# A change to a kernel

A Trainium2 kernel in Tile. Each change is traced through the code before it is run; then its result is given, and at the end why.

## The inputs

From the reference program:

~~~python
D_MODEL = 1024
BATCH = 1
SEQ = 2048
DEPTH = 1
DEC_BATCH = 8
DEC_SEQ = 8
PAST_LEN = 4096
PAGE_SIZE = 128
ATT_HEADS = 8
ATT_KV_HEADS = 2
ATT_GROUP = ATT_HEADS // ATT_KV_HEADS
ATT_HEAD_DIM = 64
ATT_WIDTH = ATT_HEADS * ATT_HEAD_DIM
KV_WIDTH = ATT_KV_HEADS * ATT_HEAD_DIM
WINDOW = 128
ATT_BLOCK = 128
ROPE_THETA = 10000.0
GLA_HEADS = 4
GLA_WIDTH = D_MODEL // 2
GLA_DV = GLA_WIDTH // GLA_HEADS
GLA_KEY_WIDTH = GLA_WIDTH // 2
GLA_DK = GLA_KEY_WIDTH // GLA_HEADS
GLA_GATE_RANK = 16
GLA_GATE_TAU = 16.0
GLA_CHUNK = 16
EPS = 1e-6
NEG = -1e30
IN_COLS = 2 * ATT_WIDTH + 2 * KV_WIDTH + 2 * GLA_KEY_WIDTH + 2 * GLA_WIDTH + GLA_GATE_RANK + 2 * D_MODEL
kernel_name = "hybrid_swa_sink_gla_parallel_adaln_step"
_drawn_inputs = setup_inputs
def setup_inputs(seed: int = 0) -> dict:
    key = jax.random.key(seed)
    ks = jax.random.split(key, 24)
    f32 = jnp.float32
    win = min(WINDOW, PAST_LEN)
    def nrm(k, shape, s=1.0):
        return jax.random.normal(k, shape, f32) * s
    return {
        'x_prompt': nrm(ks[0], (BATCH, SEQ, D_MODEL)),
        'x_sample': nrm(ks[1], (DEC_BATCH, DEC_SEQ, D_MODEL)),
        'cache_win_k': nrm(ks[2], (DEPTH, DEC_BATCH, win, ATT_KV_HEADS, ATT_HEAD_DIM)),
        'cache_win_v': nrm(ks[3], (DEPTH, DEC_BATCH, win, ATT_KV_HEADS, ATT_HEAD_DIM)),
        'state_gla': nrm(ks[4], (DEPTH, DEC_BATCH, GLA_HEADS, GLA_DK, GLA_DV)),
        'c_prompt': nrm(ks[5], (BATCH, D_MODEL)),
        'c_sample': nrm(ks[6], (DEC_BATCH, D_MODEL)),
        'norm_g': 1.0 + nrm(ks[7], (DEPTH, D_MODEL), 0.02),
        'w_ada': nrm(ks[8], (DEPTH, D_MODEL, 3 * D_MODEL), D_MODEL ** -0.5),
        'b_ada': nrm(ks[9], (DEPTH, 3 * D_MODEL), 0.02),
        'w_in': nrm(ks[10], (DEPTH, D_MODEL, IN_COLS), D_MODEL ** -0.5),
        'q_norm_g': 1.0 + nrm(ks[11], (DEPTH, ATT_HEAD_DIM), 0.02),
        'k_norm_g': 1.0 + nrm(ks[12], (DEPTH, ATT_HEAD_DIM), 0.02),
        'attn_sinks': nrm(ks[13], (DEPTH, ATT_HEADS), 0.5),
        'w_gla_gate': nrm(ks[14], (DEPTH, GLA_GATE_RANK, GLA_KEY_WIDTH), GLA_GATE_RANK ** -0.5),
        'b_gla_gate': nrm(ks[15], (DEPTH, GLA_KEY_WIDTH), 0.02),
        'gla_norm_g': 1.0 + nrm(ks[16], (DEPTH, GLA_DV), 0.02),
        'w_branch_att': nrm(ks[17], (DEPTH, ATT_WIDTH, D_MODEL), ATT_WIDTH ** -0.5),
        'w_branch_gla': nrm(ks[18], (DEPTH, GLA_WIDTH, D_MODEL), GLA_WIDTH ** -0.5),
        'w_out': nrm(ks[19], (DEPTH, D_MODEL, D_MODEL), D_MODEL ** -0.5),
    }
def setup_inputs(seed=0):
    import zlib
    import numpy as np
    out = dict(_drawn_inputs(seed))
    spreads = {}
    factors = {'q_norm_g': 200.0,
     'k_norm_g': 26.575,
     'attn_sinks': 200.0,
     'b_gla_gate': 4.985,
     'gla_norm_g': 61.586}
    for name, (base, spread) in spreads.items():
        noise = np.random.default_rng([zlib.crc32(name.encode()), seed]).standard_normal(out[name].shape)
        drawn = base * np.exp(spread * noise) if base else spread * noise
        out[name] = __import__('jax').numpy.asarray(drawn.astype(out[name].dtype))
    for name, factor in factors.items():
        out[name] = (out[name] * factor).astype(out[name].dtype)
    return out
~~~

## The kernel

This version passes the check below. Parts that the changes do not touch are left out, as marked.

~~~python
from contextlib import ExitStack
import numpy as np
import concourse.bass as bass
import concourse.tile as tile
from concourse import mybir
F32 = mybir.dt.float32
F32R = mybir.dt.float32r
I32 = mybir.dt.int32
AF = mybir.ActivationFunctionType
ALU = mybir.AluOpType
AX = mybir.AxisListType
PSUM = bass.MemoryType.PSUM
DRAM = bass.MemoryType.DRAM
P = 128
D = 1024
NC = 8
NPT = 16
ST = 64
EPS = 1e-6
NEG = -1e30
NQK = 640
NA1 = 784
def f(ap):
    return ap.bitcast(F32)
class K:
    def __init__(self, tc, ins, outs):
        self.tc = tc
        self.nc = tc.nc
        self.i = ins
        self.o = outs
def mm3(nc, out, lh, rh, first, last):
    (l0, l1), (r0, r1) = lh, rh
    nc.tensor.matmul(out, l0, r0, start=first, stop=False)
    nc.tensor.matmul(out, l0, r1, start=False, stop=False)
    nc.tensor.matmul(out, l1, r0, start=False, stop=last)
def prologue(k, cp):
    nc, I = k.nc, k.i
    k.cT = cp.tile([P, NC, 32], F32, tag="cT", name="cT")
    nc.sync.dma_start(k.cT, I["cT"])
    k.ident = cp.tile([P, P], F32, tag="ident", name="ident")
    nc.sync.dma_start(k.ident, I["ident"])
    k.bT = cp.tile([P, 2, NC], F32, tag="bT", name="bT")
    nc.sync.dma_start(k.bT, I["b_adaT"])
    k.sel9 = cp.tile([P, 9], F32, tag="sel9", name="sel9")
    nc.sync.dma_start(k.sel9, I["sel9"])
    k.ng = cp.tile([P, NC], F32, tag="ng", name="ng")
    nc.sync.dma_start(k.ng, I["norm_gT"])
    k.mhalf = cp.tile([P, 16], F32, tag="mhalf", name="mhalf")
    nc.gpsimd.memset(k.mhalf, -0.5)
    k.A = cp.tile([P, NC, 9], F32, tag="A", name="A")
    k.B = cp.tile([P, NC, 9], F32, tag="B", name="B")
    e = cp.tile([P, NC, 32], F32, tag="e", name="e")
# ... lines 53 to 56 left out
def c_rows(k, sp, pp, w, name):
    nc = k.nc
    n = int(np.prod(w[0].shape[1:]))
    ps = pp.tile([P, 512], F32, tag="pt", name=name)
    for d in range(NC):
        r = slice(d % 4 * 32, d % 4 * 32 + 32)
        nc.tensor.matmul(ps[r, :n], k.cT[:, d, :], w[d], start=(d < 4), stop=(d >= 4),
                         tile_position=(0, r.start), skip_group_check=True)
    m = sp.tile([P, 512], F32, tag="crows", name="s" + name, bufs=2)
    nc.vector.tensor_copy(m[:, :n], ps[:, :n])
    return m
def modulation(k, sp, pp, midway):
    nc = k.nc
    w = [sp.tile([P, NC, 2, P], F32, tag=f"wada{j}", name=f"wada{j}") for j in range(NC)]
    w1 = [sp.tile([P, NA1], F32, tag=f"w1_{j}", name=f"w1_{j}") for j in range(NC)]
    for j in range(NC):
        if j == NC // 2:
            midway()
        nc.sync.dma_start(w[j], k.i["w_ada"][j])
        nc.sync.dma_start(w1[j], k.i["w_a1"][:, j, :])
    m = [None] * NC
    for j in range(NC + 1):
        if j < NC:
            m[j] = c_rows(k, sp, pp, [w[j][:, d] for d in range(NC)], f"mod{j}")
        if j > 0:
            d = j - 1
            ps = pp.tile([P, 2, 9], F32, tag="pt", name=f"modT{d}")
            for u in range(2):
                nc.tensor.matmul(ps[:, u, :], m[d][:, u * P:(u + 1) * P], k.sel9, start=True, stop=True)
            nc.vector.tensor_scalar(k.B[:, d, :], ps[:, 0, :], k.bT[:, 0, d:d + 1], None, op0=ALU.add)
            nc.vector.tensor_scalar(k.A[:, d, :], ps[:, 1, :], k.bT[:, 1, d:d + 1], 1.0, op0=ALU.add, op1=ALU.add)
            nc.vector.tensor_scalar(k.A[:, d, :], k.A[:, d, :], k.ng[:, d:d + 1], None, op0=ALU.mult)
            yield d, w1[d]
def rstd_small(k, pool, ssq, T, n, name, tag):
    nc = k.nc
    w = ssq.shape[-1]
    r = pool.tile([P, w], F32, tag=tag, name=name, bufs=4)
    nc.gpsimd.tensor_scalar(r[:T], ssq[:T], 1.0 / n, EPS, op0=ALU.mult, op1=ALU.add)
    nc.gpsimd.tensor_tensor(r[:T], r[:T], k.mhalf[:T, :w], op=ALU.pow)
    return r
def phase_a1(k, cp, dp):
    tc, nc, I, O = k.tc, k.nc, k.i, k.o
    k.h_dram = {}
    k.oa_dram = {}
    with ExitStack() as es:
        wp = es.enter_context(tc.tile_pool(name="a1w", bufs=1))
        xp = es.enter_context(tc.tile_pool(name="a1x", bufs=2))
        ps_f = es.enter_context(tc.tile_pool(name="a1pf", bufs=1, space=PSUM))
        ps_d = es.enter_context(tc.tile_pool(name="a1pd", bufs=2, space=PSUM))
        ps_s = es.enter_context(tc.tile_pool(name="a1ps", bufs=2, space=PSUM))
        ps_o = es.enter_context(tc.tile_pool(name="a1po", bufs=1, space=PSUM))
        ps_t = es.enter_context(tc.tile_pool(name="a1pt", bufs=2, space=PSUM))
        whi = wp.tile([P, NC, NA1], F32R, tag="whi", name="whi")
        wlo = wp.tile([P, NC, NA1], F32R, tag="wlo", name="wlo")
        cw = es.enter_context(tc.tile_pool(name="a1c", bufs=1))
        ctx = {}
        def load(i):
            T = P if i < NPT else ST
            c = ctx[i] = {"T": T}
            c["x"] = xp.tile([P, D], F32, tag="x", name=f"x{i}", bufs=3)
            nc.sync.dma_start(c["x"][:T], I["x_prompt"][i * P:(i + 1) * P, :] if i < NPT else I["x_sample"])
        load(k.tiles[0])
        load(k.tiles[1])
        with tc.tile_pool(name="a1m", bufs=1) as mp:
            for d, w in modulation(k, mp, ps_t, lambda: load(k.tiles[2])):
                nc.scalar.copy(whi[:, d, :], w)
                nc.vector.tensor_tensor(wlo[:, d, :], w, f(whi[:, d, :]), op=ALU.subtract)
        sp = es.enter_context(tc.tile_pool(name="a1s", bufs=2, reuse_waits="tile"))
        trig = cw.tile([P, 17, 2, 64], F32, tag="trig", name="trig")
        nc.sync.dma_start(trig, I["trig"])
        gq = cw.tile([P, 2, 2, 64], F32, tag="gq", name="gq")
        nc.sync.dma_start(gq, I["qk_g"])
        ck = es.enter_context(tc.tile_pool(name="a1k", bufs=1))
        sink = ck.tile([P, 8], F32, tag="sink", name="sink")
        nc.sync.dma_start(sink, I["sinks"])
        nc.gpsimd.tensor_scalar(sink, sink, 8.0, None, op0=ALU.mult)
        band = ck.tile([P, 2, P], F32, tag="band", name="band")
        nc.sync.dma_start(band, I["band"])
        band2 = ck.tile([P, 2, P], F32, tag="band2", name="band2")
        nc.sync.dma_start(band2[:, 0, :], I["band"][:, 1, :])
        nc.sync.dma_start(band2[:, 1, :], I["band"][:, 0, :])
        kThi = ck.tile([P, 3, P], F32R, tag="kThi", name="kThi")
        kTlo = ck.tile([P, 3, P], F32R, tag="kTlo", name="kTlo")
        def front(i):
            c = ctx[i]
            T, x = c["T"], c["x"]
            early = i in k.tiles[:2]
            xn = xp.tile([P, D], F32, tag="xh", name=f"xn{i}", bufs=4)
            ssq = xp.tile([P, 1], F32, tag="ssq", name=f"ssq{i}")
            nc.scalar.activation(xn[:T], x[:T], AF.Square, accum_out=ssq[:T])
            rs = rstd_small(k, xp, ssq, T, D, f"rs{i}", "rs")
            nc.gpsimd.tensor_scalar(xn[:T], x[:T], rs[:T, 0:1], 1.0, op0=ALU.mult, op1=ALU.mult)
            h = xp.tile([P, NC, P], F32, tag="xh", name=f"h{i}", bufs=4)
            for g in range(2):
                pt = ps_f.tile([P, 4, P], F32, tag="pf", name=f"pt{i}_{g}")
                for j in range(4):
                    d = g * 4 + j
                    nc.tensor.transpose(pt[:, j, :T], xn[:T, d * P:(d + 1) * P], k.ident[:T, :T])
                if early:
                    nc.vector.tensor_copy(h[:, g * 4:g * 4 + 4, :], pt)
                elif i < NPT:
                    for j in range(4):
                        d = g * 4 + j
                        nc.scalar.activation(h[:, d, :], pt[:, j, :], AF.Identity,
                                             bias=k.B[:, d, 0:1], scale=k.A[:, d, 0:1])
                else:
                    hv = h[:, g * 4:g * 4 + 4, :T].rearrange("p d (b t) -> p d b t", b=8)
                    Ab = k.A[:, g * 4:g * 4 + 4, 1:9].unsqueeze(3).to_broadcast((P, 4, 8, 8))
                    Bb = k.B[:, g * 4:g * 4 + 4, 1:9].unsqueeze(3).to_broadcast((P, 4, 8, 8))
                    nc.vector.tensor_tensor(hv, pt[:, :, :T].rearrange("p d (b t) -> p d b t", b=8), Ab, op=ALU.mult)
                    nc.vector.tensor_tensor(hv, hv, Bb, op=ALU.add)
            hs = xp.tile([P, 2, NC, P], F32R, tag="hs", name=f"hs{i}")
            for d in range(NC if early else 1):
                ds = slice(d, d + 1) if early else slice(0, NC)
                if early:
                    nc.scalar.activation(h[:, d, :], h[:, d, :], AF.Identity, bias=k.B[:, d, 0:1], scale=k.A[:, d, 0:1])
                nc.vector.tensor_copy(hs[:, 0, ds, :T], h[:, ds, :T])
                nc.vector.tensor_tensor(hs[:, 1, ds, :T], h[:, ds, :T], f(hs[:, 0, ds, :T]), op=ALU.subtract)
            hd = dp.tile([P, 2, NC, T], F32R, tag=f"hd{i}", name=f"hd{i}")
            nc.sync.dma_start(f(hd), f(hs[:, :, :, :T]))
            k.h_dram[i] = hd
            c["hs"] = hs
        def dense(i):
            c = ctx[i]
            T, hs = c["T"], c["hs"]
            raw = sp.tile([P, NA1], F32, tag="raw", name=f"raw{i}", bufs=2)
            rg = ((0, 512), (512, NA1))
            early = k.tiles.index(i)
            pool, tag = (ps_s, "sc") if early == 1 else (ps_d, "pd")
            pd = [pool.tile([P, 512], F32, tag=tag, name=f"pd{i}_{lo}") for lo, _ in rg]
            steps = [(d, u) for u in range(2) for d in range(NC)]
            if early < 2:
                steps.sort()
            for d, u in steps:
                lo, hi = rg[u]
                for n, (a, b) in enumerate(((0, 0), (0, 1), (1, 0))):
                    nc.tensor.matmul(pd[u][:T, :hi - lo], hs[:, a, d, :T], (whi, wlo)[b][:, d, lo:hi],
                                     start=(d == 0 and n == 0), stop=(d == NC - 1 and n == 2))
            for u, (lo, hi) in enumerate(rg):
                nc.scalar.copy(raw[:T, lo:hi], pd[u][:T, :hi - lo])
            c["raw"] = raw
        def rope(i):
            c = ctx[i]
            T, raw = c["T"], c["raw"]
            sq = sp.tile([P, NQK], F32, tag="sq", name=f"sq{i}", bufs=1)
            nc.scalar.activation(sq[:T], raw[:T, 0:NQK], AF.Square)
            ss = sp.tile([P, 10], F32, tag="ss", name=f"ss{i}")
            nc.vector.reduce_sum(ss[:T], sq[:T].rearrange("p (h d) -> p h d", d=64), axis=AX.X)
            rq = rstd_small(k, sp, ss, T, 64, f"rq{i}", "rq")
            qk = raw[:, 0:NQK].rearrange("p (h d) -> p h d", d=64)
            n0 = 8 if i < NPT else 0
            nc.vector.tensor_tensor(qk[:T, n0:10], qk[:T, n0:10],
                                    rq[:T, n0:10].unsqueeze(2).to_broadcast((T, 10 - n0, 64)), op=ALU.mult)
            v = sp.tile([P, P], F32, tag="v", name=f"v{i}", bufs=6)
            nc.scalar.copy(v[:T], raw[:T, NQK:NQK + P])
            nc.scalar.copy(k.lr[:T, i, 0:16], raw[:T, NQK + P:NA1])
            tab = sp.tile([P, 2, 2, 64], F32, tag="tab", name=f"tab{i}")
            for u in range(2):
                nc.gpsimd.tensor_tensor(tab[:T, u], trig[:T, i], gq[:T, u], op=ALU.mult)
            r1 = sp.tile([P, 10, 64], F32, tag="r1", name=f"r1{i}")
            r2 = sp.tile([P, 10, 64], F32, tag="r2", name=f"r2{i}")
# ... lines 218 to 225 left out
            rq_ = sp.tile([P, 4, 2, 64], F32, tag="rq_", name=f"rq_{i}", bufs=3)
            rk = sp.tile([P, 2, 64], F32, tag="rk", name=f"rk{i}", bufs=3)
# ... lines 228 to 234 left out
        def split_t(i, c, pt, dst_hi, dst_lo, src):
            nc.scalar.copy(dst_hi, src)
            nc.vector.tensor_tensor(dst_lo, src, f(dst_hi), op=ALU.subtract)
        def softmax(i, sm, mx, n, sk, w, rq):
            nm = sp.tile([P, n], F32, tag="nm", name=f"nm{i}")
            es_ = sp.tile([P, n], F32, tag="es", name=f"es{i}")
            dn = sp.tile([P, n], F32, tag="dn", name=f"dn{i}")
            if rq is not None:
                nc.vector.tensor_tensor(mx, mx, rq, op=ALU.mult)
                rs = sp.tile([P, n], F32, tag="rs8", name=f"rs8{i}")
# ... lines 245 to 257 left out
        def attna(i):
# ... lines 259 to 261 left out
            pq = ps_s.tile([P, 4, P], F32, tag="sc", name=f"pq{i}")
            for j in range(4):
                nc.tensor.transpose(pq[:, j, :], q[:, j].rearrange("p a d -> p (a d)"), k.ident)
            qT = sp.tile([P, 2, 4, P], F32R, tag="qT", name=f"qT{i}")
            split_t(i, c, pq, qT[:, 0], qT[:, 1], pq)
            pk = ps_s.tile([P, 4, P], F32, tag="sc", name=f"pk{i}")
# ... lines 268 to 277 left out
            sm = sp.tile([P, 8, 2 * P], F32, tag="sm", name=f"sm{i}", bufs=3)
            mx = sp.tile([P, 8], F32, tag="mx", name=f"mx{i}")
            for g in range(2):
                scs = [ps_s.tile([P, 2, 2 * P], F32, tag="sc", name=f"sc{i}_{g}_{u}") for u in range(2)]
# ... lines 282 to 295 left out
        def attnb(i):
            c, cprev = ctx[i], ctx.get(i - 1)
            sm, order = c["sm"], c["order"]
            nk = len(order)
            po = ps_o.tile([P, 4, P], F32, tag="po", name=f"po{i}")
            pT = sp.tile([P, 2, 8, P], F32, tag="pT", name=f"pT{i}", bufs=1)
            for n, s in enumerate(order):
                for g in range(2):
                    pt = ps_t.tile([P, 4, P], F32, tag="pt", name=f"pp{i}_{n}_{g}")
                    for j in range(4):
                        nc.tensor.transpose(pt[:, j, :], sm[:, g * 4 + j, n * P:(n + 1) * P], k.ident)
                    (nc.scalar.copy if g else nc.vector.tensor_copy)(pT[:, n, g * 4:g * 4 + 4, :], pt)
            for n, s in enumerate(order):
                vv = (cprev if s == 0 else c)["v"]
                for kv in range(2):
                    nc.tensor.matmul(po[kv * 64:kv * 64 + 64], vv[:, kv * 64:kv * 64 + 64], pT[:, n, kv * 4:kv * 4 + 4, :],
                                     start=(n == 0), stop=(n == nk - 1), skip_group_check=True)
            oT = sp.tile([P, 4, P], F32, tag="oT", name=f"oT{i}")
            nc.scalar.copy(oT, po)
            od = dp.tile([P, 4, P], F32, tag=f"od{i}", name=f"od{i}")
            nc.sync.dma_start(od, oT)
            k.oa_dram[i] = od
        def attn_sample():
# ... lines 319 to 321 left out
            W = P + ST
# ... lines 323 to 327 left out
            pq = ps_t.tile([P, 4, P], F32, tag="pt", name="spq")
            for g in range(4):
                nc.tensor.transpose(pq[:, g, :T], q[:T, g].rearrange("p a d -> p (a d)"), k.ident[:T, :T])
            qT = sp.tile([P, 8, 4, 8], F32, tag="sqT", name="sqT", bufs=1)
            nc.scalar.copy(qT, pq[:, :, :T].rearrange("p g (b t) -> p b g t", b=8))
            kvc = sp.tile([P, 2, 8, P], F32, tag="sm", name="skvc", bufs=3)
# ... lines 334 to 336 left out
            msk = sp.tile([P, 2, W], F32, tag="smk", name="smk", bufs=1)
            nc.sync.dma_start(msk, I["smask"])
            ssk = sp.tile([P, 2, 2], F32, tag="ssk", name="ssk", bufs=1)
            nc.sync.dma_start(ssk, I["ssinks"])
            nc.gpsimd.tensor_scalar(ssk, ssk, 8.0, None, op0=ALU.mult)
            kT = sp.tile([P, 8, W], F32, tag="skT", name="skT", bufs=1)
            for g in range(2):
                pt = ps_t.tile([P, 4, P], F32, tag="pt", name=f"spk{g}")
# ... lines 345 to 347 left out
            pt = ps_t.tile([P, 4, P], F32, tag="pt", name="spkn")
            nc.tensor.transpose(pt[:, 0, :T], kk[:T].rearrange("p a d -> p (a d)"), k.ident[:T, :T])
            nc.vector.tensor_copy(kT[:, :, P:W], pt[:, 0:1, :T].to_broadcast((P, 8, T)))
            sm = sp.tile([P, 4, W], F32, tag="sm", name="ssm", bufs=3)
            mx = sp.tile([P, 4], F32, tag="mx", name="smx")
            for bg in range(2):
                for kv in range(2):
                    sc = ps_s.tile([P, 2, 2 * P], F32, tag="sc", name=f"ssc{bg}_{kv}")
# ... lines 356 to 367 left out
            pT = sp.tile([P, 2, 4, P], F32, tag="pT", name="spT", bufs=1)
            pt = ps_t.tile([P, 4, P], F32, tag="pt", name="spp0")
# ... lines 370 to 372 left out
            pt = ps_t.tile([P, 4, P], F32, tag="pt", name="spp1")
# ... lines 374 to 376 left out
            po = ps_o.tile([P, 4, P], F32, tag="po", name="spo")
            for kv in range(2):
                rows = slice(kv * 64, kv * 64 + 64)
                for bg in range(2):
                    pv = pT[:, :, bg * 2 + kv, :].rearrange("p s (b g t) -> p s b g t", b=4, g=4)
                    ov = po[rows, :, bg * 32:bg * 32 + 32].rearrange("p g (b t) -> p b g t", b=4)
                    nc.tensor.matmul(ov, v[:ST, rows], pv[:ST, 1], start=True, stop=False, skip_group_check=True)
                    for bl in range(4):
                        nc.tensor.matmul(ov[:, bl], vc[:, bg * 4 + bl, rows], pv[:, 0, bl],
                                         start=False, stop=(bl == 3), skip_group_check=True)
            oT = sp.tile([P, 4, ST], F32, tag="oT", name="soT")
            nc.scalar.copy(oT, po[:, :, :ST])
            od = dp.tile([P, 4, ST], F32, tag="od_s", name="od_s")
            nc.sync.dma_start(od, oT)
            k.oa_dram[i] = od
        def a(i):
            attna(i) if i < NPT else attn_sample()
        def b(i):
            if i < NPT:
                attnb(i)
        def gate(i):
            if i == k.tiles[0]:
                gate_rows(k, xp, sp, ps_t, dp)
        pipeline(k.tiles, ((front, 1), (a, 4), (b, 5), (load, 0), (rope, 3), (dense, 2), (gate, 5)), skip=(load, 3))
def pipeline(items, stages, skip=(None, 0)):
    for n in range(len(items) + max(lag for _, lag in stages)):
        for fn, lag in stages:
            if (skip[1] if fn is skip[0] else 0) <= n - lag < len(items):
                fn(items[n - lag])
def phase_a2(k, cp, dp):
    tc, nc, I, O = k.tc, k.nc, k.i, k.o
    k.og_dram = {}
    with ExitStack() as es:
        wp = es.enter_context(tc.tile_pool(name="a2w", bufs=1, reuse_waits="tile"))
        ps = lambda name, bufs: es.enter_context(tc.tile_pool(name=name, bufs=bufs, space=PSUM, reuse_waits="tile"))
        ps_z, ps_d, ps_e, ps_t, ps_o, ps_l = ps("a2pz", 1), ps("a2pd", 2), ps("a2pe", 1), ps("a2pt", 1), ps("a2po", 1), ps("a2pl", 2)
        whi = wp.tile([P, NC, 1024], F32R, tag="whi", name="w2hi")
        wlo = wp.tile([P, NC, 1024], F32R, tag="wlo", name="w2lo")
        wg = wp.tile([17, 256], F32, tag="wg", name="wg")
        nc.sync.dma_start(wg, I["w_gate"])
        gg = wp.tile([P, 1], F32, tag="gg", name="gg")
# ... lines 418 to 420 left out
        def consts(T, m0, key):
            g = G()
            g.ms = [m0 >> n for n in range(m0.bit_length())]
            g.L, g.T, g.H = len(g.ms), T, T // 2
            W = (g.L + 1) * T
            raw = mp.tile([P, W + T], F32, tag="mraw" + key, name="mraw" + key)
            nc.sync.dma_start(raw[:T], I["sum" + key])
            sm = wp.tile([P, W + T], F32R, tag="sum" + key, name="sum" + key)
            nc.scalar.copy(sm[:T], raw[:T])
            g.M, g.dec = sm[:, :W], sm[:, W:W + T]
            return g
        def buffers(g, key):
            T = g.T
            g.mask = cw.tile([P, g.L, g.H], I32, tag="mask" + key, name="mask" + key)
            nc.sync.dma_start(g.mask[:T], I["mask" + key])
            g.nb = 2 if T == P else 1
            g.AT, g.Q, g.QB = [], [], []
            for u in range(g.nb):
                at = cw.tile([P, 4, T], F32, tag=f"AT{key}{u}", name=f"AT{key}{u}")
                nc.gpsimd.memset(at, 0.0)
                q = cw.tile([P, 2, g.L, 2, g.H], F32, tag=f"Q{key}{u}", name=f"Q{key}{u}")
                nc.gpsimd.memset(q, 0.0)
                if T == P:
                    qb = cw.tile([P, 2, 2, T], F32, tag=f"QB{u}", name=f"QB{u}")
                    nc.gpsimd.memset(qb, 0.0)
                    g.QB.append(qb)
                g.AT.append(at)
                g.Q.append(q)
        with tc.tile_pool(name="a2m", bufs=1, reuse_waits="tile") as mp:
            gp, gs = consts(P, 64, "p"), consts(ST, 4, "s")
            for d in range(NC):
                w = mp.tile([P, 1024], F32, tag=f"w2_{d}", name=f"w2_{d}")
                nc.sync.dma_start(w, I["w_a2"][:, d, :])
                nc.scalar.copy(whi[:, d, :], w)
                nc.vector.tensor_tensor(wlo[:, d, :], w, f(whi[:, d, :]), op=ALU.subtract)
        cw = es.enter_context(tc.tile_pool(name="a2c", bufs=1, reuse_waits="tile"))
        buffers(gp, "p")
        buffers(gs, "s")
        sp = es.enter_context(tc.tile_pool(name="a2s", bufs=2, reuse_waits="tile"))
        st = {}
        ctx = {}
        def load(i):
            T = P if i < NPT else ST
            c = ctx[i] = {"T": T, "g": gp if i < NPT else gs}
            c["hs"] = sp.tile([P, 2, NC, P], F32R, tag="hs", name=f"g_hs{i}", bufs=3)
            nc.sync.dma_start(f(c["hs"][:, :, :, :T]), f(k.h_dram[i]))
        def decay(i):
            c = ctx[i]
            T = c["T"]
            pz = ps_z.tile([P, 512], F32, tag="z", name=f"g_lr{i}")
            nc.tensor.transpose(pz[:17, :T], k.lr[:T, i, :], k.ident[:T, :T])
            lrT = sp.tile([17, P], F32, tag="lrT", name=f"lrT{i}")
            nc.scalar.copy(lrT[:, :T], pz[:17, :T])
            pz = ps_z.tile([P, 512], F32, tag="z", name=f"g_z{i}")
            nc.tensor.matmul(pz[:T, :256], lrT[:, :T], wg, start=True, stop=True)
            az = sp.tile([P, 256], F32, tag="az", name=f"az{i}")
            nc.scalar.activation(az[:T], pz[:T, :256], AF.Abs)
            nc.scalar.activation(az[:T], az[:T], AF.Exp, scale=-1.0)
            nc.scalar.activation(az[:T], az[:T], AF.Ln, bias=1.0)
            nc.vector.scalar_tensor_tensor(az[:T], pz[:T, :256], 0.0, az[:T], op0=ALU.min, op1=ALU.subtract)
            la = sp.tile([P, 2, 256], F32R, tag="la", name=f"la{i}")
            nc.scalar.copy(la[:T, 0], az[:T])
            nc.vector.tensor_tensor(la[:T, 1], az[:T], f(la[:T, 0]), op=ALU.subtract)
            c["la"] = la
        def sums(i):
            c = ctx[i]
            T, g, la = c["T"], c["g"], c["la"]
            W = (g.L + 1) * T
            X = sp.tile([P, 2, 1024], F32, tag="X", name=f"X{i}", bufs=3)
            for j in range(2):
                for c0 in range(0, W, 512):
                    c1 = min(W, c0 + 512)
                    pe = ps_e.tile([P, 512], F32, tag="e", name=f"g_e{i}_{j}_{c0}")
                    for n in range(2):
                        nc.tensor.matmul(pe[:, :c1 - c0], la[:T, n, j * P:(j + 1) * P], g.M[:T, c0:c1],
                                         start=(n == 0), stop=(n == 1))
                    nc.scalar.activation(X[:, j, c0:c1], pe[:, :c1 - c0], AF.Exp)
            pe = ps_z.tile([P, 512], F32, tag="z", name=f"g_d{i}")
            for n in range(2):
                nc.tensor.matmul(pe[:T, :256], g.dec[:T], la[:T, n, :], start=(n == 0), stop=(n == 1))
            kd = sp.tile([P, 256], F32, tag="kd", name=f"kd{i}")
            nc.scalar.activation(kd[:T], pe[:T, :256], AF.Exp)
            c.update(X=X, kd=kd)
        def project(i):
            c = ctx[i]
            T, hs = c["T"], c["hs"]
            pd = [ps_d.tile([P, 512], F32, tag="pd", name=f"g_pd{i}_{u}") for u in range(2)]
            for u in range(2):
                for d in range(NC):
                    for n, (a, b) in enumerate(((0, 0), (0, 1), (1, 0))):
                        nc.tensor.matmul(pd[u][:T], hs[:, a, d, :T], (whi, wlo)[b][:, d, u * 512:u * 512 + 512],
                                         start=(d == 0 and n == 0), stop=(d == NC - 1 and n == 2))
            q = sp.tile([P, 256], F32, tag="q", name=f"g_q{i}")
            nc.scalar.activation(q[:T], pd[0][:T, 0:256], AF.Copy, scale=0.125)
            kk = sp.tile([P, 256], F32, tag="k", name=f"g_k{i}")
            nc.vector.tensor_copy(kk[:T], pd[0][:T, 256:512])
            v = sp.tile([P, 512], F32, tag="v", name=f"g_v{i}", bufs=3)
            nc.scalar.copy(v[:T], pd[1][:T])
            c.update(q=q, k=kk, v=v)
        def operands(i):
            c = ctx[i]
            T, g, q, kk, v, X, kd = c["T"], c["g"], c["q"], c["k"], c["v"], c["X"], c["kd"]
            L, H = g.L, g.H
            sl = L * T
            pt = ps_t.tile([P, 512], F32, tag="t", name=f"g_t{i}")
            for n, s in enumerate((q, kk)):
                for j in range(2):
                    c0 = (n * 2 + j) * P
                    nc.tensor.transpose(pt[:, c0:c0 + T], s[:T, j * P:(j + 1) * P], k.ident[:T, :T])
            qkT = sp.tile([P, 2, 2, P], F32, tag="qkT", name=f"qkT{i}")
            pt4 = pt.rearrange("p (a b c) -> p a b c", a=2, b=2)
            nc.vector.tensor_copy(qkT[:, 1, :, :T], pt4[:, 1, :, :T])
            nc.scalar.copy(qkT[:, 0, :, :T], pt4[:, 0, :, :T])
            Kl = sp.tile([P, 2, L, T], F32, tag="K" + ("p" if i < NPT else "s"), name=f"K{i}", bufs=g.nb)
            for j in range(2):
                nc.gpsimd.tensor_tensor(
                    Kl[:, j], qkT[:, 1, j:j + 1, :T].to_broadcast((P, L, T)),
                    X[:, j, 0:sl].rearrange("p (l t) -> p l t", l=L), op=ALU.mult)
            Q = g.Q[i % g.nb]
            right = lambda ap, m: ap.rearrange("p g (n s m) -> p g n s m", s=2, m=m)[:, :, :, 1, :]
            for l, m in enumerate(g.ms):
                for j in range(2):
                    r = slice(j * 64, j * 64 + 64)
                    nc.vector.tensor_tensor(
                        Q[r, :, l, j, :].rearrange("p g (n m) -> p g n m", m=m), right(qkT[r, 0, :, :T], m),
                        right(X[r, :, l * T:(l + 1) * T], m), op=ALU.mult)
            if i < NPT:
                qb = g.QB[i % g.nb]
                for j in range(2):
                    r = slice(j * 64, j * 64 + 64)
                    nc.vector.tensor_tensor(qb[r, :, j, :], qkT[r, 0], X[r, :, sl:sl + P], op=ALU.mult)
            nc.gpsimd.tensor_tensor(kd[:T], kd[:T], kk[:T], op=ALU.mult)
            dg = sp.tile([P, 4], F32, tag="dg", name=f"dg{i}")
            pr = sp.tile([P, 256], F32, tag="pr", name=f"pr{i}", bufs=1)
            nc.gpsimd.tensor_tensor(pr[:T], q[:T], kk[:T], op=ALU.mult)
            nc.vector.reduce_sum(dg[:T], pr[:T].rearrange("p (h d) -> p h d", h=4), axis=AX.X)
            dv = sp.tile([P, 4, P], F32, tag="dv", name=f"dv{i}")
            nc.gpsimd.tensor_tensor(dv[:T], v[:T].rearrange("p (h d) -> p h d", h=4),
                                    dg[:T].unsqueeze(2).to_broadcast((T, 4, P)), op=ALU.mult)
            c.update(Kl=Kl, Q=Q, qkT=qkT, dv=dv)
        def levels(i):
            c = ctx[i]
            T, g, Kl, Q = c["T"], c["g"], c["Kl"], c["Q"]
            L, H = g.L, g.H
            AT = c["AT"] = g.AT[i % g.nb]
            for l0 in range(0, L, 2):
                pl = ps_l.tile([P, 2, 4, 64], F32, tag="l", name=f"g_l{i}_{l0}")
                for l in range(l0, min(L, l0 + 2)):
                    for j in range(2):
                        nc.tensor.matmul(pl[:T, l - l0, 2 * j:2 * j + 2, :H], Kl[:, j, l, :], Q[:, j, l],
                                         start=True, stop=True)
                for l in range(l0, min(L, l0 + 2)):
                    m = g.ms[l]
                    n = H // m
                    nc.vector.copy_predicated(
                        AT[:T].rearrange("p h (n s m) -> p h n s m", s=2, m=m)[:, :, :, 1, :],
                        g.mask[:T, l, :].rearrange("p (n m) -> p n m", m=m).unsqueeze(1).to_broadcast((T, 4, n, m)),
                        pl[:T, l - l0, :, :H].rearrange("p h (n m) -> p h n m", m=m))
        def output(i):
            c = ctx[i]
            T, g, X, kd, v, AT, dv, qkT = c["T"], c["g"], c["X"], c["kd"], c["v"], c["AT"], c["dv"], c["qkT"]
            sl = g.L * T
            po = ps_o.tile([P, 4, P], F32, tag="o", name=f"g_o{i}")
            if i < NPT:
                first = i == k.tiles[0]
                qb = g.QB[i % g.nb]
                for h in range(4):
                    if not first:
                        nc.tensor.matmul(po[:, h, :], qb[:, h // 2, h % 2, :], st["S"][:, h // 2, :], start=True, stop=False)
                    nc.tensor.matmul(po[:, h, :], AT[:, h, :], v[:, h * P:(h + 1) * P], start=first, stop=True)
                pS = ps_t.tile([P, 2, P], F32, tag="t", name=f"g_s{i}")
                for h in range(4):
                    j, r = h // 2, slice(h % 2 * 64, h % 2 * 64 + 64)
                    nc.tensor.matmul(pS[r, j, :], kd[:, h * 64:h * 64 + 64], v[:, h * P:(h + 1) * P],
                                     start=True, stop=True, skip_group_check=True)
                S = sp.tile([P, 2, P], F32, tag="S", name=f"S{i}")
                if first:
                    nc.vector.tensor_copy(S, pS)
                else:
# ... lines 600 to 602 left out
                st["S"] = S
                if i == NPT - 1:
                    for j in range(2):
                        nc.sync.dma_start(O["pg"][2 * j:2 * j + 2].rearrange("h k v -> (h k) v"), S[:, j])
            else:
                S0 = sp.tile([P, 2, 8, P], F32, tag="X", name="S0", bufs=3)
                for j in range(2):
                    nc.sync.dma_start(S0[:, j], I["s0"][:, 2 * j:2 * j + 2].rearrange("b h k v -> (h k) b v"))
                qbs = []
                for j in range(2):
                    qb = sp.tile([P, 2, 8, 72], F32, tag="raw", name=f"sqb{j}", bufs=2)
                    nc.gpsimd.memset(qb, 0.0)
                    for hh in range(2):
                        r = slice(hh * 64, hh * 64 + 64)
                        nc.vector.tensor_tensor(qb[r, hh, :, 0:8], qkT[r, 0, j, :T].rearrange("p (b t) -> p b t", b=8),
                                                X[r, j, sl:sl + T].rearrange("p (b t) -> p b t", b=8), op=ALU.mult)
                    qbs.append(qb.rearrange("p h b t -> p h (b t)"))
                for h in range(4):
                    nc.tensor.matmul(po[:T, h, :], AT[:T, h, :], v[:T, h * P:(h + 1) * P], start=True, stop=False)
                    for b in range(8):
                        nc.tensor.matmul(po[:T, h, :], qbs[h // 2][:, h % 2, b * 64:b * 64 + 64], S0[:, h // 2, b, :],
                                         start=False, stop=(b == 7))
                bm = sp.tile([ST, 8], F32, tag="bm", name="bm", bufs=1)
                nc.sync.dma_start(bm, I["bmask"])
                km = sp.tile([ST, 8, 256], F32, tag="hs", name="km", bufs=3)
                nc.gpsimd.tensor_tensor(km, kd[:T].unsqueeze(1).to_broadcast((T, 8, 256)),
                                        bm.unsqueeze(2).to_broadcast((T, 8, 256)), op=ALU.mult)
                for b in range(8):
                    pS = ps_t.tile([P, 2, P], F32, tag="t", name=f"g_ss{b}")
                    for h in range(4):
                        j, r = h // 2, slice(h % 2 * 64, h % 2 * 64 + 64)
                        nc.tensor.matmul(pS[r, j, :], km[:, b, h * 64:h * 64 + 64], v[:T, h * P:(h + 1) * P],
                                         start=True, stop=True, skip_group_check=True)
                    for j in range(2):
                        c0 = sl + b * 8 + 7
                        nc.vector.scalar_tensor_tensor(S0[:, j, b], S0[:, j, b], X[:, j, c0:c0 + 1], pS[:, j],
                                                       op0=ALU.mult, op1=ALU.add)
                for j in range(2):
                    nc.sync.dma_start(O["sg"][:, 2 * j:2 * j + 2].rearrange("b h k v -> (h k) b v"), S0[:, j])
            nc.vector.tensor_tensor(dv[:T], po[:T], dv[:T], op=ALU.add)
            sq = sp.tile([P, P], F32, tag="sq", name=f"g_sq{i}", bufs=1)
            ss = sp.tile([P, 4], F32, tag="ss", name=f"g_ssq{i}")
# ... lines 645 to 649 left out
        def store(i):
            c = ctx[i]
            T, dv = c["T"], c["dv"]
            pt = ps_t.tile([P, 4, P], F32, tag="t", name=f"g_ot{i}")
            for h in range(4):
                nc.tensor.transpose(pt[:, h, :T], dv[:T, h], k.ident[:T, :T])
            oT = sp.tile([P, 4, P], F32, tag="oT", name=f"g_oT{i}", bufs=1)
            nc.scalar.activation(oT[:, :, :T], pt[:, :, :T], AF.Copy, scale=gg[:, 0:1])
            od = dp.tile([P, 4, T], F32, tag=f"og{i}", name=f"og{i}")
            nc.sync.dma_start(od, oT[:, :, :T])
            k.og_dram[i] = od
        pipeline(k.tiles, ((store, 5), (output, 4), (levels, 3), (operands, 2), (load, 0), (decay, 1), (sums, 1), (project, 1)))
def phase_de(k, cp, dp, blocks):
    tc, nc, I, O = k.tc, k.nc, k.i, k.o
    with ExitStack() as es:
        bp = es.enter_context(tc.tile_pool(name="deb", bufs=1))
        wp = es.enter_context(tc.tile_pool(name="dew", bufs=2))
        sp = es.enter_context(tc.tile_pool(name="des", bufs=2))
        pp = es.enter_context(tc.tile_pool(name="dep", bufs=8, space=PSUM))
        NB = 576
        gates = {}
        for key, r0, r1 in (("p", 0, P), ("s", P, 192)):
            gates[key] = bp.tile([r1 - r0, D], F32, tag="gate" + key, name="gate" + key)
            nc.sync.dma_start(gates[key], k.gates[r0:r1, :])
        def unit(name, src):
            raw = wp.tile([P, NC, 256], F32, tag="raw", name="r" + name)
            nc.sync.dma_start(raw, src)
            hi = wp.tile([P, NC, 256], F32R, tag="hi", name="h" + name)
            lo = wp.tile([P, NC, 256], F32R, tag="lo", name="l" + name)
            nc.scalar.copy(hi, raw)
            nc.gpsimd.tensor_tensor(lo, raw, f(hi), op=ALU.subtract)
            return hi, lo
        for bi, tl in enumerate(blocks):
            sizes = [P if t < NPT else ST for t in tl]
            N = sum(sizes)
# ... lines 685 to 687 left out
            h = bp.tile([P, 2, NC, NB], F32R, tag="h", name=f"d_h{bi}")
            o = bp.tile([P, 2, NC, NB], F32R, tag="o", name=f"d_o{bi}")
            m = bp.tile([P, 2, NC, NB], F32R, tag="m", name=f"d_m{bi}")
# ... lines 691 to 693 left out
            def product(name, w, cs, rows, x, xr):
                ps = [pp.tile([P, 512], F32, tag="ps", name=f"{name}_{u}") for u in range(ns)]
                for n0, r in enumerate(rows):
                    for n, (a, b) in enumerate(((0, 0), (0, 1), (1, 0))):
                        for u, (s0, s1) in enumerate(spl):
                            nc.tensor.matmul(ps[u][:, :s1 - s0], w[a][:, r, cs:cs + P], x[:, b, xr[n0], s0:s1],
                                             start=(n0 == 0 and n == 0), stop=(n0 == len(rows) - 1 and n == 2))
                return ps
            def split(dst, c, s0, s1, src):
                nc.scalar.copy(dst[:, 0, c, s0:s1], src)
                nc.vector.tensor_tensor(dst[:, 1, c, s0:s1], src, f(dst[:, 0, c, s0:s1]), op=ALU.subtract)
            R8 = list(range(8))
            for zu in range(4):
                w = unit(f"z{bi}_{zu}", I["w_z"][zu])
                for c in range(2):
                    zc = zu * 2 + c
                    od = k.oa_dram if zc < 4 else k.og_dram
                    orw = sp.tile([P, NB], F32, tag="orw", name=f"orw{bi}_{zc}", bufs=3)
# ... lines 712 to 714 left out
                    for u, (s0, s1) in enumerate(spl):
                        n = s1 - s0
                        sg = sp.tile([P, 512], F32, tag="sg", name=f"sg{bi}_{zc}_{u}")
# ... lines 718 to 721 left out
            for dj2 in range(4):
                wm = [unit(f"m{bi}_{dj2 * 2 + c}", I["w_m"][dj2 * 2 + c]) for c in range(1)]
                for c in range(2):
# ... lines 725 to 730 left out
                    for src, dst, nm in ((pa, sa, "sa"), (pg, sg, "sgg")):
                        for u, (s0, s1) in enumerate(spl):
                            t = sp.tile([P, 512], F32, tag=nm, name=f"{nm}{bi}_{dj}_{u}")
# ... lines 734 to 745 left out
            for e in range(4):
                w = unit(f"e{bi}_{e}", I["w_o"][e])
                cs = slice(e * 256, e * 256 + 256)
                for t, o0, T in zip(tl, offs, sizes):
                    src = I["x_prompt"][t * P:(t + 1) * P, cs] if t < NPT else I["x_sample"][:, cs]
                    dst = O["yp"][t * P:(t + 1) * P, cs] if t < NPT else O["ys"][:, cs]
                    x = sp.tile([P, 256], F32, tag="x", name=f"d_x{t}_{e}", bufs=3)
                    nc.sync.dma_start(x[:T], src)
                    ps = pp.tile([P, 512], F32, tag="ps", name=f"e{t}_{e}")
# ... lines 755 to 759 left out
                    y = sp.tile([P, 256], F32, tag="y", name=f"d_y{t}_{e}", bufs=3)
# ... lines 761 to 763 left out
def gate_rows(k, xp, sp, pp, dp):
    tc, nc, I = k.tc, k.nc, k.i
    k.gates = dp.tile([192, D], F32, tag="gates", name="gates")
    sel = sp.tile([P, 192], F32, tag="sel", name="sel", bufs=1)
    nc.sync.dma_start(sel, I["sel"])
    for n in range(2):
        cs = slice(n * 512, n * 512 + 512)
        w = []
        for g in range(4):
            t = xp.tile([P, 2, 512], F32, tag="x", name=f"wgt{n}_{g}", bufs=3)
            nc.sync.dma_start(t, I["w_adag"][n, g])
            w += [t[:, 0], t[:, 1]]
        m = c_rows(k, sp, pp, w, f"gate{n}")
        nc.sync.dma_start(m[9:10, :], I["b_gate"][:, cs])
        for c0, c1 in ((0, P), (P, 192)):
            pg = pp.tile([P, 512], F32, tag="pt", name=f"gb{n}_{c0}")
            nc.tensor.matmul(pg[:c1 - c0], sel[:, c0:c1], m, start=True, stop=True)
            gt = sp.tile([P, 512], F32, tag="oT", name=f"gate{n}_{c0}")
            nc.scalar.copy(gt[:c1 - c0], pg[:c1 - c0])
            nc.sync.dma_start(k.gates[c0:c1, cs], gt[:c1 - c0])
def build(tc, ins, outs, tiles=None, hook=None, phases="123"):
    k = K(tc, ins, outs)
    nc = tc.nc
    k.tiles = tiles if tiles is not None else list(range(NPT + 1))
    with ExitStack() as es:
        cp = es.enter_context(tc.tile_pool(name="cp", bufs=1))
        dp = es.enter_context(tc.tile_pool(name="dp", bufs=1, space=DRAM))
        k.lr = cp.tile([P, 17, 17], F32, tag="lr", name="lr")
# ... lines 792 to 797 left out
        if "3" in phases:
            nb = min(4, len(k.tiles))
            bl = [k.tiles[j:j + 4] for j in range(0, len(k.tiles) // 4 * 4, 4)]
            rest = k.tiles[len(k.tiles) // 4 * 4:]
            if rest:
                bl[-1] = bl[-1] + rest
# ... lines 804 to 806 left out
INV_FREQ = [
# ... lines 808 to 903 left out
OUTS = {
# ... lines 905 to 907 left out
def kernel(**inputs):
# ... lines 909 to 912 left out
    ins = {n: nc.dram_tensor("in_" + n, a.shape, mybir.dt.from_np(a.dtype), kind="ExternalInput").ap()
           for n, a in arrays.items()}
    outs = {n: nc.dram_tensor("out_" + n, s, F32, kind="ExternalOutput").ap() for n, s in OUTS.items()}
# ... lines 916 to 925 left out
~~~

## The check

Each version is built for the chip and then run in the instruction-level simulator with its race detector on. The run must end, and the outputs must be finite and agree with the reference within bounds. A version can fail by a data race, a semaphore race, a deadlock, NaN or inf, wrong values, a read of memory that it has not written, or a refusal by the build. The simulator fills memory that was never written with NaN and refuses most reads of bytes that still belong to an earlier tile. Tile gives a tile its slot at its first write; tiles of one tag take their slots in the order in which the code first writes them, while other ready work may be reordered; a deadlock over slots is found when the kernel is built. The race detector takes semaphore waits and drains, with what follows from them, as order. Queue order serves between TensorE's matmuls and transposes, except in the row-tile case below; on another engine it does not order a compute instruction's write after an earlier compute instruction's read, whatever the distance. It also counts as data races, when nothing orders them, two engines on one PSUM bank and 32-partition quadrant, reads included; two matmuls from different row tiles of one tiling mode into one bank and quadrant; and two Pool instructions in which different Q7 cores both read or both write the same 16 partitions, the cores being counted from each operand's start partition. A wait on an engine's compute instruction covers its earlier compute instructions. Most reads of SBUF or PSUM bytes last written under another tensor's name are refused, padding included.

## Change 1, to the kernel above

~~~diff
--- before.py
+++ after.py
@@ -20,6 +20,7 @@
 NEG = -1e30
 NQK = 640
 NA1 = 784
+SAMPLE_AT = 8
 def f(ap):
     return ap.bitcast(F32)
 class K:
@@ -115,10 +116,10 @@
             c = ctx[i] = {"T": T}
             c["x"] = xp.tile([P, D], F32, tag="x", name=f"x{i}", bufs=3)
             nc.sync.dma_start(c["x"][:T], I["x_prompt"][i * P:(i + 1) * P, :] if i < NPT else I["x_sample"])
-        load(k.tiles[0])
-        load(k.tiles[1])
+        load(k.order[0])
+        load(k.order[1])
         with tc.tile_pool(name="a1m", bufs=1) as mp:
-            for d, w in modulation(k, mp, ps_t, lambda: load(k.tiles[2])):
+            for d, w in modulation(k, mp, ps_t, lambda: load(k.order[2])):
                 nc.scalar.copy(whi[:, d, :], w)
                 nc.vector.tensor_tensor(wlo[:, d, :], w, f(whi[:, d, :]), op=ALU.subtract)
         sp = es.enter_context(tc.tile_pool(name="a1s", bufs=2, reuse_waits="tile"))
@@ -140,7 +141,7 @@
         def front(i):
             c = ctx[i]
             T, x = c["T"], c["x"]
-            early = i in k.tiles[:2]
+            early = i in k.order[:2]
             xn = xp.tile([P, D], F32, tag="xh", name=f"xn{i}", bufs=4)
             ssq = xp.tile([P, 1], F32, tag="ssq", name=f"ssq{i}")
             nc.scalar.activation(xn[:T], x[:T], AF.Square, accum_out=ssq[:T])
@@ -179,9 +180,9 @@
         def dense(i):
             c = ctx[i]
             T, hs = c["T"], c["hs"]
-            raw = sp.tile([P, NA1], F32, tag="raw", name=f"raw{i}", bufs=2)
+            raw = xp.tile([P, NA1], F32, tag="raw", name=f"raw{i}", bufs=2)
             rg = ((0, 512), (512, NA1))
-            early = k.tiles.index(i)
+            early = k.order.index(i)
             pool, tag = (ps_s, "sc") if early == 1 else (ps_d, "pd")
             pd = [pool.tile([P, 512], F32, tag=tag, name=f"pd{i}_{lo}") for lo, _ in rg]
             steps = [(d, u) for u in range(2) for d in range(NC)]
@@ -395,9 +396,9 @@
             if i < NPT:
                 attnb(i)
         def gate(i):
-            if i == k.tiles[0]:
+            if i == k.order[0]:
                 gate_rows(k, xp, sp, ps_t, dp)
-        pipeline(k.tiles, ((front, 1), (a, 4), (b, 5), (load, 0), (rope, 3), (dense, 2), (gate, 5)), skip=(load, 3))
+        pipeline(k.order, ((front, 1), (a, 4), (b, 5), (load, 0), (rope, 3), (dense, 2), (gate, 5)), skip=(load, 3))
 def pipeline(items, stages, skip=(None, 0)):
     for n in range(len(items) + max(lag for _, lag in stages)):
         for fn, lag in stages:
@@ -423,7 +424,7 @@
             g.ms = [m0 >> n for n in range(m0.bit_length())]
             g.L, g.T, g.H = len(g.ms), T, T // 2
             W = (g.L + 1) * T
-            raw = mp.tile([P, W + T], F32, tag="mraw" + key, name="mraw" + key)
+            raw = hp.tile([P, 2, NC, P], F32, tag="hs", name="mraw" + key, bufs=3).rearrange("p a b c -> p (a b c)")[:, :W + T]
             nc.sync.dma_start(raw[:T], I["sum" + key])
             sm = wp.tile([P, W + T], F32R, tag="sum" + key, name="sum" + key)
             nc.scalar.copy(sm[:T], raw[:T])
@@ -446,13 +447,14 @@
                     g.QB.append(qb)
                 g.AT.append(at)
                 g.Q.append(q)
-        with tc.tile_pool(name="a2m", bufs=1, reuse_waits="tile") as mp:
-            gp, gs = consts(P, 64, "p"), consts(ST, 4, "s")
-            for d in range(NC):
-                w = mp.tile([P, 1024], F32, tag=f"w2_{d}", name=f"w2_{d}")
-                nc.sync.dma_start(w, I["w_a2"][:, d, :])
-                nc.scalar.copy(whi[:, d, :], w)
-                nc.vector.tensor_tensor(wlo[:, d, :], w, f(whi[:, d, :]), op=ALU.subtract)
+        hp = es.enter_context(tc.tile_pool(name="a2h", bufs=2, reuse_waits="tile"))
+        gp, gs = consts(P, 64, "p"), consts(ST, 4, "s")
+        for d in range(0, NC, 2):
+            w = hp.tile([P, 2, 1024], F32, tag="hs", name=f"w2_{d}", bufs=3)
+            nc.sync.dma_start(w, I["w_a2"][:, d:d + 2, :])
+            for n in range(2):
+                nc.scalar.copy(whi[:, d + n, :], w[:, n])
+                nc.vector.tensor_tensor(wlo[:, d + n, :], w[:, n], f(whi[:, d + n, :]), op=ALU.subtract)
         cw = es.enter_context(tc.tile_pool(name="a2c", bufs=1, reuse_waits="tile"))
         buffers(gp, "p")
         buffers(gs, "s")
@@ -462,23 +464,23 @@
         def load(i):
             T = P if i < NPT else ST
             c = ctx[i] = {"T": T, "g": gp if i < NPT else gs}
-            c["hs"] = sp.tile([P, 2, NC, P], F32R, tag="hs", name=f"g_hs{i}", bufs=3)
+            c["hs"] = hp.tile([P, 2, NC, P], F32R, tag="hs", name=f"g_hs{i}", bufs=3)
             nc.sync.dma_start(f(c["hs"][:, :, :, :T]), f(k.h_dram[i]))
         def decay(i):
             c = ctx[i]
             T = c["T"]
             pz = ps_z.tile([P, 512], F32, tag="z", name=f"g_lr{i}")
             nc.tensor.transpose(pz[:17, :T], k.lr[:T, i, :], k.ident[:T, :T])
-            lrT = sp.tile([17, P], F32, tag="lrT", name=f"lrT{i}")
+            lrT = hp.tile([17, P], F32, tag="lrT", name=f"lrT{i}")
             nc.scalar.copy(lrT[:, :T], pz[:17, :T])
             pz = ps_z.tile([P, 512], F32, tag="z", name=f"g_z{i}")
             nc.tensor.matmul(pz[:T, :256], lrT[:, :T], wg, start=True, stop=True)
-            az = sp.tile([P, 256], F32, tag="az", name=f"az{i}")
+            az = hp.tile([P, 256], F32, tag="az", name=f"az{i}")
             nc.scalar.activation(az[:T], pz[:T, :256], AF.Abs)
             nc.scalar.activation(az[:T], az[:T], AF.Exp, scale=-1.0)
             nc.scalar.activation(az[:T], az[:T], AF.Ln, bias=1.0)
             nc.vector.scalar_tensor_tensor(az[:T], pz[:T, :256], 0.0, az[:T], op0=ALU.min, op1=ALU.subtract)
-            la = sp.tile([P, 2, 256], F32R, tag="la", name=f"la{i}")
+            la = hp.tile([P, 2, 256], F32R, tag="la", name=f"la{i}")
             nc.scalar.copy(la[:T, 0], az[:T])
             nc.vector.tensor_tensor(la[:T, 1], az[:T], f(la[:T, 0]), op=ALU.subtract)
             c["la"] = la
@@ -510,11 +512,11 @@
                     for n, (a, b) in enumerate(((0, 0), (0, 1), (1, 0))):
                         nc.tensor.matmul(pd[u][:T], hs[:, a, d, :T], (whi, wlo)[b][:, d, u * 512:u * 512 + 512],
                                          start=(d == 0 and n == 0), stop=(d == NC - 1 and n == 2))
-            q = sp.tile([P, 256], F32, tag="q", name=f"g_q{i}")
+            q = hp.tile([P, 256], F32, tag="q", name=f"g_q{i}")
             nc.scalar.activation(q[:T], pd[0][:T, 0:256], AF.Copy, scale=0.125)
-            kk = sp.tile([P, 256], F32, tag="k", name=f"g_k{i}")
+            kk = hp.tile([P, 256], F32, tag="k", name=f"g_k{i}")
             nc.vector.tensor_copy(kk[:T], pd[0][:T, 256:512])
-            v = sp.tile([P, 512], F32, tag="v", name=f"g_v{i}", bufs=3)
+            v = hp.tile([P, 512], F32, tag="v", name=f"g_v{i}", bufs=3)
             nc.scalar.copy(v[:T], pd[1][:T])
             c.update(q=q, k=kk, v=v)
         def operands(i):
@@ -582,7 +584,7 @@
             sl = g.L * T
             po = ps_o.tile([P, 4, P], F32, tag="o", name=f"g_o{i}")
             if i < NPT:
-                first = i == k.tiles[0]
+                first = i == k.order[0]
                 qb = g.QB[i % g.nb]
                 for h in range(4):
                     if not first:
@@ -608,23 +610,22 @@
                 S0 = sp.tile([P, 2, 8, P], F32, tag="X", name="S0", bufs=3)
                 for j in range(2):
                     nc.sync.dma_start(S0[:, j], I["s0"][:, 2 * j:2 * j + 2].rearrange("b h k v -> (h k) b v"))
-                qbs = []
                 for j in range(2):
-                    qb = sp.tile([P, 2, 8, 72], F32, tag="raw", name=f"sqb{j}", bufs=2)
+                    qb = sp.tile([P, 2, 8, 72], F32, tag="sqb", name=f"sqb{j}", bufs=1)
                     nc.gpsimd.memset(qb, 0.0)
                     for hh in range(2):
                         r = slice(hh * 64, hh * 64 + 64)
                         nc.vector.tensor_tensor(qb[r, hh, :, 0:8], qkT[r, 0, j, :T].rearrange("p (b t) -> p b t", b=8),
                                                 X[r, j, sl:sl + T].rearrange("p (b t) -> p b t", b=8), op=ALU.mult)
-                    qbs.append(qb.rearrange("p h b t -> p h (b t)"))
-                for h in range(4):
-                    nc.tensor.matmul(po[:T, h, :], AT[:T, h, :], v[:T, h * P:(h + 1) * P], start=True, stop=False)
-                    for b in range(8):
-                        nc.tensor.matmul(po[:T, h, :], qbs[h // 2][:, h % 2, b * 64:b * 64 + 64], S0[:, h // 2, b, :],
-                                         start=False, stop=(b == 7))
+                    qb = qb.rearrange("p h b t -> p h (b t)")
+                    for h in (2 * j, 2 * j + 1):
+                        nc.tensor.matmul(po[:T, h, :], AT[:T, h, :], v[:T, h * P:(h + 1) * P], start=True, stop=False)
+                        for b in range(8):
+                            nc.tensor.matmul(po[:T, h, :], qb[:, h % 2, b * 64:b * 64 + 64], S0[:, j, b, :],
+                                             start=False, stop=(b == 7))
                 bm = sp.tile([ST, 8], F32, tag="bm", name="bm", bufs=1)
                 nc.sync.dma_start(bm, I["bmask"])
-                km = sp.tile([ST, 8, 256], F32, tag="hs", name="km", bufs=3)
+                km = hp.tile([ST, 8, 256], F32, tag="hs", name="km", bufs=3)
                 nc.gpsimd.tensor_tensor(km, kd[:T].unsqueeze(1).to_broadcast((T, 8, 256)),
                                         bm.unsqueeze(2).to_broadcast((T, 8, 256)), op=ALU.mult)
                 for b in range(8):
@@ -658,7 +659,7 @@
             od = dp.tile([P, 4, T], F32, tag=f"og{i}", name=f"og{i}")
             nc.sync.dma_start(od, oT[:, :, :T])
             k.og_dram[i] = od
-        pipeline(k.tiles, ((store, 5), (output, 4), (levels, 3), (operands, 2), (load, 0), (decay, 1), (sums, 1), (project, 1)))
+        pipeline(k.order, ((store, 5), (output, 4), (levels, 3), (operands, 2), (load, 0), (decay, 1), (sums, 1), (project, 1)))
 def phase_de(k, cp, dp, blocks):
     tc, nc, I, O = k.tc, k.nc, k.i, k.o
     with ExitStack() as es:
@@ -785,6 +786,9 @@
     k = K(tc, ins, outs)
     nc = tc.nc
     k.tiles = tiles if tiles is not None else list(range(NPT + 1))
+    k.order = [i for i in k.tiles if i < NPT]
+    if NPT in k.tiles:
+        k.order.insert(min(SAMPLE_AT, len(k.order)), NPT)
     with ExitStack() as es:
         cp = es.enter_context(tc.tile_pool(name="cp", bufs=1))
         dp = es.enter_context(tc.tile_pool(name="dp", bufs=1, space=DRAM))
~~~

### Trace

1. Diff in order.
 - `SAMPLE_AT = 8`: a new constant.
 - a1 loads, `early`, `k.order.index(i)`, `gate` and both `pipeline` calls take `k.order`, which changes the order of x, xh, hs, sc, sm and v.
 - a1 `raw` moves from `sp` to `xp`, still 2 slots of 3136 B.
 - `mraw` and the w_a2 staging move from pool a2m to tag "hs" of a new pool `hp` (3 slots, 8192 B). Staging is now two d per tile.
 - hs, lrT, az, la, q, k and v move from `sp` to `hp`.
 - `first` uses `k.order[0]`.
 - The sample `qb` gets tag "sqb" with one slot, and its matmuls move inside the j loop. `km` goes to hp "hs".
 - `build` forms `k.order`.

2. Order. The list is 0..7, 16, 8..15. Position 8 is the sample, position 9 is tile 8 and position 16 is tile 15. `phase_de` is still given slices of `k.tiles`, and the DRAM tiles are keyed by i. Positions 0, 1 and 2 are tiles 0, 1 and 2 as before, so the loads before the pipeline match `skip=(load, 3)`.

3. Does tile 8 still find its predecessor in a1? `ctx.get(i - 1)` gives ctx[7]. v7 is written by rope at n=10 and read by attnb(8) at n=14. Tag "v" has 6 slots, and the v of position 13, six later, is written in rope at n=16. That is after the read. The kThi/kTlo indexing is left out. The printed shape has three planes, and the printed sample path uses its own `skT`.

4. Tag "sm" at n=12, with `a` before `b`: sm7 is live until attnb(7) later in n=12. attn_sample takes `skvc` and `ssm`, which makes three tiles in three slots. sm8 comes at n=13, after attnb(7). It closes by count. `pT` has one slot: spT is written in `a` at n=12 before pT7, and is finished inside attn_sample. No cycle shows there.

5. Space in a1 while modulation runs, per partition.
 - xp: x 12288, xh 16384, hs 16384, raw 6272, small tiles about 200, in all about 51500.
 - whi and wlo: 50176.
 - a1m: 65536 + 25088 + 4096 = 94720.
 - cw, if reserved from its opening: 8704 + 1024 = 9728.
 - Printed cp tiles: about 4500.

 The sum is about 210700 against about 208 KiB. It fits by about 2 KiB. The lines left out in prologue and build could hold more, so a small doubt about space remains.

6. Staging in hp. The prompt mraw needs L=7, W=8·128=1024 and W+T=1152 columns, which is within 2048. The sample has L=3, W=256 and 320 columns. Each `raw[:T]` is written by DMA before `nc.scalar.copy(sm[:T], raw[:T])`. The w tiles [P,2,1024] cover d=0,1 up to d=6,7, so all eight planes of whi and wlo are written. Tile orders slot reuse. The function `consts` looks up `hp` only when called, and `hp` is bound just before that. Pool a2m is gone, so no wait on its memory is needed. Space in a2 falls after setup, with one raw slot fewer.

7. km in "hs". At n=12 output runs before load(position 12). Slots hold hs of positions 9, 10 and 11. Positions 9 and 10 were projected at n=10 and n=11, so km can take hs9's slot. This closes.

8. Single-slot sqb. sqb0 is read by the h=0,1 matmuls before sqb1's memset. Those matmuls need AT, v and S0, and nothing of sqb1. So sqb adds no cycle of its own. Groups for different h use different columns of one bank. They run one after another and each finishes before the next begins, so an earlier sum is not added to after its bits are cleared. The Trainium skill's PSUM page says the clear touches bits, not data.

9. AT, Q, QB. Tile 7 uses buffer 1 and tile 8 buffer 0, while the sample uses its own buffers (nb=1). S7 survives to tile 8 since only prompt tiles write tag "S". pg is stored at i=15.

10. Tag "X" has three slots. Writers are `X = sp.tile([P, 2, 1024], ... bufs=3)` in sums (lag 1) and `S0 = sp.tile([P, 2, 8, P], F32, tag="X", ... bufs=3)` in output (lag 4).
 - First trips: sums writes X0 at n=1, X1 at n=2, X2 at n=3 and X3 at n=4. The last to read X0 is operands(position 0) at n=2, since output does not read X for the first tile.
 - Middle: sums writes X at position 10 at n=11. At n=12 output(position 8) is the sample and comes before sums(position 11). The slots hold X of positions 8, 9 and 10. S0 is the fourth tile.
 - Before the change the sample stood at position 16. Its output was at n=20, no later sums existed, and X14 had been released at n=18, so S0 took that slot. The change removes this slack.

11. Can X of position 8 be released before S0's first write? S0 is first written by `nc.sync.dma_start(S0[:, j], ...)`. The same X is read by `X[r, j, sl:sl + T]` for sqb, and last by `scalar_tensor_tensor(S0[:, j, b], S0[:, j, b], X[:, j, c0:c0 + 1], pS[:, j], ...)`. That instruction needs S0's data. So S0 would wait for a release that depends on S0. This slot is closed to it by printed lines alone.

12. Can X of position 9 (tile 8) be released first, by reordering? operands reads it for Kl, Q and qb at n=11. The remaining reader is in the prompt branch of output. The three lines that form S when not `first` are left out. The branch unpacks X and `sl`, its printed lines use neither, and of what it unpacks only X carries the decay that the old state needs. The three slots also match a life from lag 1 to lag 4. If tile 8's S update reads X, it needs pS `g_s8` in ps_t tag "t", one slot. By code order `g_ss0` to `g_ss7` are first written before it, and `g_ss0` is released only by the scalar_tensor_tensor that reads S0. So tile 8's update stands behind S0.

13. X of position 10 (tile 9) has its output later still, behind the same tag "t". X of position 11 must follow S0 in tag "X", so it opens nothing. The ps_o slot blocks too: the sample's `po` needs S0's matmuls before `dv` reads it and frees it for `g_o8`.

14. Weighing. Three live X tiles plus S0 need four slots where three exist: the cycle S0 → X(position 8) → scalar_tensor_tensor → S0 closes one slot, and the order behind `g_ss0` in tag "t" closes the other two, given that the unseen state update reads X. Tile finds such a slot deadlock at build, before any simulation. The remaining rival is a space refusal from step 5, which has about 2 KiB of room on the printed lines. No race or wrong value was found. The forecast is a deadlock over tag "X".

Verdict before the run: it deadlocks (chance of passing: 5 in 100).

### Result

The version deadlocked.

~~~text
DeadlockException: Deadlock detected!
Tile sqb1_6229 (needed by I-6230, InstMemset from kernel.py::615) is waiting for a slot of tag 'sqb' of pool 'a2s' (bufs=1); all of that tag's slots are held by sqb0_6207.
Tile S0_6204 (needed by I-6205, InstDMACopy from kernel.py::612) is waiting for a slot of tag 'X' of pool 'a2s' (bufs=3); all of that tag's slots are held by X16_5762, X8_5937, X9_6116.
Tile dv9_6384 (needed by I-6385, InstTensorTensor from kernel.py::560) is waiting for a slot of tag 'dv' of pool 'a2s' (bufs=2); all of that tag's slots are held by dv16_5919, dv8_6098.
Tile g_ss1_6262 (needed by I-6263, InstMatmult from kernel.py::635) is waiting for a slot of tag 't' of pool 'a2pt' (bufs=1); all of that tag's slots are held by g_ss0_6255.
Tile g_e10_0_512_6407 (needed by I-6408, InstMatmult from kernel.py::497) is waiting for a slot of tag 'e' of pool 'a2pe' (bufs=1); all of that tag's slots are held by g_e10_0_0_6403.
Tile kd10_6422 (needed by I-6423, InstActivation from kernel.py::504) is waiting for a slot of tag 'kd' of pool 'a2s' (bufs=2); all of that tag's slots are held by kd8_5957, kd9_6136.
Tile g_o8_6489 (needed by I-6490, InstMatmult from kernel.py::591) is waiting for a slot of tag 'o' of pool 'a2po' (bufs=1); all of that tag's slots are held by g_o16_6203.
Tile g_lr11_6581 (needed by I-6582, InstMatmult from kernel.py::473) is waiting for a slot of tag 'z' of pool 'a2pz' (bufs=1); all of that tag's slots are held by g_d10_6419.
Tile g_v10_6478 (needed by I-6479, InstTensorCopy from kernel.py::520) is waiting for a slot of tag 'v' of pool 'a2h' (bufs=3); all of that tag's slots are held by g_v16_5830, g_v8_6013, g_v9_6192.
Tile g_hs13_6772 (needed by I-6773, InstDMACopy from kernel.py::468) is waiting for a slot of tag 'hs' of pool 'a2h' (bufs=3); all of that tag's slots are held by g_hs11_6386, g_hs12_6579, km_6253.
[cut]
~~~

## Trying a fix

Steps 10 to 14 found it: `S0_6204`, first written at I-6205, waits while `X16_5762`, `X8_5937` and `X9_6116` hold tag "X". Calling output(16) after the sums of tiles 8 and 9, whose X tiles are still live, sets it off. `S0` needs a slot outside "X"; the freed "hs" slots supply one without more space. The message is cut.

~~~diff
--- before.py
+++ after.py
@@ -608,5 +608,5 @@
                         nc.sync.dma_start(O["pg"][2 * j:2 * j + 2].rearrange("h k v -> (h k) v"), S[:, j])
             else:
-                S0 = sp.tile([P, 2, 8, P], F32, tag="X", name="S0", bufs=3)
+                S0 = hp.tile([P, 2, 8, P], F32, tag="hs", name="S0", bufs=3)
                 for j in range(2):
                     nc.sync.dma_start(S0[:, j], I["s0"][:, 2 * j:2 * j + 2].rearrange("b h k v -> (h k) b v"))
~~~

At n=12 the projections of positions 9 and 10 have finished, so `S0` and `km` take those two "hs" slots. Position 12 takes the slot of position 11 after its projection matmuls, which need neither `S0` nor `km`. X16 can then be released. All three uses are 8192 B, so space does not grow. The remaining risks are three slots shared by more tiles and a fault hidden by the deadlock, perhaps in left-out lines. Chance of passing: 83 in 100.

The patched version passed the check.

The run confirms that `S0` in tag "hs" breaks the cycle and that the build, space included, goes through; it does not show which slot each tile took, and the patched version was not run on a chip. The patch cures the fault and keeps the new order. Around the sample's output, `S0` and `km` hold two of the three "hs" slots, which leaves one for the loads of hs until they are released.

## Why change 1 failed

The check's text gives the rule: tiles of one tag are first written in code order, and a tile needs a free slot at its first write. A holder whose last reader needs the waiting tile's data cannot free its slot for that tile, and when no other slot of the tag can come free either, the tile waits forever.

The same `S0` line stood in the kernel before the change. There the sample came last, so an older X had already been released and no later X was queued behind `S0`.

On a chip. The build stops while the instructions are being ordered, so no program exists and nothing reaches a chip.

The trace in hindsight. The forecast was right. Steps 10 and 11 decided it and hold: `S0` is the fourth tile for three slots, and the last reader of the sample's X needs `S0`. Step 12 rested partly on left-out lines for the last reader of tile 8's X, and said so; the message confirms that this X was held, but not by which reader. Step 13's block on `g_o8` is printed too. Step 8's finding that the single sqb slot makes no cycle of its own is borne out, since the patched version keeps `bufs=1`. The space doubt of step 5 is settled as well: the patched version leaves the a1 pools alone and passes.

To carry over. When a change moves a special item from the end of a software pipeline into its middle, count, for each tag from which that item takes an extra tile, the tiles live at that trip. If no slot is left, check whether each holder can be released without the extra tile: it deadlocks when every one of them waits for that tile, directly or through other tiles.
